# A change to a kernel

A Trainium2 kernel in Tile. Each change is traced through the code before it is run; then its result is given, and at the end why.

## The inputs

From the reference program:

~~~python
D_MODEL = 2048
BATCH = 1
SEQ = 256
DEPTH = 2
N_MIXERS = 2
N_GDN_LAYERS = (DEPTH + 1) // 2
N_DSA_LAYERS = DEPTH // 2
GDN_QK_HEADS = 16
GDN_V_HEADS = 32
GDN_DK = 128
GDN_DV = 128
GDN_CONV = 4
GDN_CHUNK = 64
GDN_QK_W = GDN_QK_HEADS * GDN_DK
GDN_V_W = GDN_V_HEADS * GDN_DV
GDN_IN_W = 2 * GDN_QK_W + 2 * GDN_V_W + 2 * GDN_V_HEADS
DSA_HEADS = 16
DSA_KV_HEADS = 4
DSA_GROUP = DSA_HEADS // DSA_KV_HEADS
DSA_DH = 128
IDX_HEADS = 16
IDX_DIM = 128
TOPK_MAX = 256
Q_BLOCK = 128
DSA_IN_W = DSA_HEADS * DSA_DH + 2 * DSA_KV_HEADS * DSA_DH + IDX_HEADS * IDX_DIM + IDX_DIM + IDX_HEADS
N_BUCKETS = 32
MAX_DISTANCE = 128
D_FF = 5120
FFN_CONV = 3
PLE_DIM = 256
DN_ALPHA = (2.0 * DEPTH) ** 0.25
DN_BETA = (8.0 * DEPTH) ** -0.25
LN_EPS = 1e-5
RMS_EPS = 1e-6
kernel_name = "hybrid_gdn_dsa_convglu_deepnorm"
~~~

The reference program's inputs, by name, type and shape:

~~~text
x: float32 [1, 256, 2048]
p: float32 [2, 1, 256, 256]
gdn_w_in: float32 [1, 2048, 12352]
gdn_conv_w: float32 [1, 4, 8192]
gdn_a_log: float32 [1, 32]
gdn_dt_bias: float32 [1, 32]
gdn_norm_g: float32 [1, 128]
gdn_w_o: float32 [1, 4096, 2048]
dsa_w_in: float32 [1, 2048, 5264]
dsa_kidx_ln_g: float32 [1, 128]
dsa_kidx_ln_b: float32 [1, 128]
dsa_w_o: float32 [1, 2048, 2048]
rel_bias: float32 [32, 16]
ln1_g: float32 [2, 2048]
ln1_b: float32 [2, 2048]
ffn_w_gate: float32 [2, 2048, 5120]
ffn_w_up: float32 [2, 2048, 5120]
ffn_conv_w: float32 [2, 3, 5120]
ffn_w_down: float32 [2, 5120, 2048]
ln2_g: float32 [2, 2048]
ln2_b: float32 [2, 2048]
ple_w_proj: float32 [2, 256, 2048]
ple_w_gate: float32 [2, 2048, 2048]
~~~

## The kernel

This version passes the check below. Parts that the changes do not touch are left out, as marked.

~~~python
import math
from contextlib import ExitStack
import numpy as np
import concourse.bass as bass
from concourse import mybir
F32 = mybir.dt.float32
F32R = mybir.dt.float32r
I32 = mybir.dt.int32
AF = mybir.ActivationFunctionType
ALU = mybir.AluOpType
PSUM = bass.MemoryType.PSUM
DRAM = bass.MemoryType.DRAM
P = 128
S = 256
D = 2048
KT = D // P
D_FF = 5120
ALPHA = 4.0 ** 0.25
LN_EPS = 1e-5
RMS_EPS = 1e-6
BIG = 3.0e38
SENT = -3.4e38
NR = 383
W_AHEAD = 1000
C_IDENT, C_TRI, C_QMIN, C_CMIN, C_CAUSAL, C_XINIT, C_ONES = 0, 128, 256, 384, 512, 640, 896
N_CONST = 1024
def constants():
# ... lines 28 to 43 left out
    b = np.where(d < 16, d, np.minimum(large, 31))
    return c, (np.arange(32)[:, None] == b[None, :]).astype(np.float32)
def bcast(ap, n, axis):
    dims = [list(x) for x in ap.ap]
    dims.insert(axis, [0, n])
    return bass.AP(tensor=ap.tensor, offset=ap.offset, ap=dims)
class Trunk:
    def __init__(self, nc, tc, ctx, t):
        self.nc, self.tc, self.t = nc, tc, t
        pool = lambda **k: ctx.enter_context(tc.tile_pool(**k))
        self.const = pool(name="const", bufs=1)
        self.hl = pool(name="hl", bufs=3)
# ... lines 56 to 58 left out
        self.wp = pool(name="wp", bufs=3, side="right")
        self.mm = pool(name="mm", bufs=4, space=PSUM)
        self.sp = pool(name="sp", bufs=2, space=PSUM)
        self.dr = pool(name="dr", bufs=2, space=DRAM)
        self.ident = self.const.tile([P, P], F32, tag="ident", name="ident")
        nc.sync.dma_start(out=self.ident, in_=t["cst"][:, C_IDENT:C_IDENT + P])
        cst = self.cst = self.cp.tile([P, N_CONST - P], F32, tag="cst", name="cst")
        self.tri = cst[:, C_TRI - P:C_TRI - P + P]
# ... lines 67 to 71 left out
        self.xT = self.xtp.tile([P, KT, 2, S], F32R, tag="xT", name="xT")
        self.behind, self.first = [], ()
    def after(self, ins, to, sync=False):
        kind = mybir.DependencyClass.Sync if sync else mybir.DependencyClass.NoSync
        self.tc.add_manual_dep(ins.ins, to.ins.name, mybir.DependencyInfo(kind, mybir.DependencyReason.DATA),
                               reason="order")
    def weights(self, src, rows, nk, *cols):
        nc = self.nc
        shape = [P, nk, sum(n for _, n in cols)]
        raw = self.wp.tile(shape, F32, tag="raw", name="raw")
        o = 0
        for c0, n in cols:
            nc.sync.dma_start(out=raw[:, :, o:o + n],
                              in_=src[rows:rows + nk * P, c0:c0 + n].rearrange("(k p) n -> p k n", p=P))
            o += n
        hi = self.hl.tile(shape, F32R, tag="hi", name="hi")
        lo = self.hl.tile(shape, F32R, tag="lo", name="lo")
        with self.tc.high_priority(offset=W_AHEAD):
            act = nc.scalar.activation(hi, raw, AF.Copy)
            ins = nc.vector.tensor_tensor(lo, raw, hi.bitcast(F32), op=ALU.subtract)
        if self.behind:
            self.after(ins, self.behind.pop())
        if self.first:
            for y, to in zip((act, ins), self.first):
                self.after(y, to)
            self.first = ()
        return hi, lo
    def gemm_t_steps(self, src, c0, n, x, done, kt=KT):
        nc = self.nc
        for c in range(c0, c0 + n, 256):
            w = min(256, c0 + n - c)
            nt = [(o, min(P, w - o)) for o in range(0, w, P)]
            ps = [self.mm.tile([P, 512], F32, tag="mm", name="mm_ps") for _ in nt]
            nk = 1024 // w
            for k0 in range(0, kt, nk):
                hi, lo = self.weights(src, k0 * P, nk, (c, w))
                for k in range(nk):
                    for (o, m), q in zip(nt, ps):
                        nc.tensor.matmul(q[:m, :], hi[:, k, o:o + m], x[:, k0 + k].rearrange("p a b -> p (a b)"),
                                         start=k0 + k == 0, stop=False)
                for k in range(nk):
                    for (o, m), q in zip(nt, ps):
                        self.tail = nc.tensor.matmul(q[:m, S:], lo[:, k, o:o + m], x[:, k0 + k, 0, :],
                                                     start=False, stop=k0 + k == kt - 1)
                if k0 + nk < kt:
                    yield
            for (o, m), q in zip(nt, ps):
                done((c - c0 + o) // P, q[:m, :])
            yield
    def gemm_steps(self, src, c0, n, x, kt, done, also=()):
        nc = self.nc
        cols = ((c0, n), *also)
        n = sum(m for _, m in cols)
        ps = [self.mm.tile([P, 512], F32, tag="mm", name="b_ps") for _ in range(2)]
        nk = min(1 << (1024 // n).bit_length() - 1, kt)
        for k0 in range(0, kt, nk):
            m = min(nk, kt - k0)
            hi, lo = self.weights(src, k0 * P, m, *cols)
            for halves in (range(2),) if k0 + m < kt else ((0,), (1,)):
                for k in range(m):
                    for a in halves:
# ... lines 133 to 135 left out
                for k in range(m):
                    for a in halves:
                        self.last = nc.tensor.matmul(ps[a][:, :n], x(k0 + k)[:, 0, a * P:(a + 1) * P], lo[:, k, :],
                                                     start=False, stop=k0 + k == kt - 1)
                if k0 + m == kt:
                    done(a, ps[a][:, :n])
            yield
    def parted(self, pool, name, n):
        a = self.big.tile([P, 32, 2, S], F32R, tag="big", name=name + "A")
        b = pool.tile([P, n - 32, 2, S], F32R, tag=name + "B", name=name + "B") if n > 32 else None
        return lambda k: a[:, k] if k < 32 else b[:, k - 32]
    @staticmethod
    def go_(*steps):
        steps = list(steps)
        while steps:
            steps = [g for g in steps if next(g, steps) is not steps]
    def gemm_t(self, *args):
        self.go_(self.gemm_t_steps(*args))
    def gemm(self, *args):
        self.go_(self.gemm_steps(*args))
    def fold(self, pool, out, ps):
        nc = self.nc
        m = ps.shape[0]
        t = pool.tile([P, S], F32, tag="fold", name="fold", bufs=2)
        nc.scalar.activation(t[:m], ps[:, S:], AF.Copy)
        nc.vector.tensor_tensor(out, ps[:, :S], t[:m], op=ALU.add)
    def split(self, hi, lo, src):
        return (self.nc.scalar.activation(hi, src, AF.Copy),
                self.nc.vector.tensor_tensor(lo, src, hi.bitcast(F32), op=ALU.subtract))
    def to_xT(self, xT, x, a, k0, to=None):
        ps = self.sp.tile([P, 4, P], F32, tag="sp", name="t_ps")
        for k in range(4):
            self.turned = self.nc.tensor.transpose(ps[:, k], x[:, k * P:(k + 1) * P], self.ident)
            if to is not None:
                self.after(self.turned, to)
        return self.split(xT[:, k0:k0 + 4, 0, a * P:(a + 1) * P], xT[:, k0:k0 + 4, 1, a * P:(a + 1) * P], ps)
    def rows(self, pool, src, n, tag, bufs=1, start=None):
        r = pool.tile([P, n], F32, tag=tag, name=tag, bufs=bufs)
        ins = self.nc.gpsimd.dma_start(out=r, in_=bass.AP(tensor=src.tensor, offset=src.offset, ap=[[0, P], [1, n]]))
        if start is not None:
            self.after(ins, start, sync=True)
        return r
    def columns(self, pool, srcs, tag):
        nc = self.nc
        n = sum(x.shape[0] for x in srcs)
        r = pool.tile([n, P], F32, tag=tag + "_r", name=tag + "_r")
# ... lines 182 to 185 left out
        ps = self.sp.tile([P, n], F32, tag="sp", name="col_ps")
        nc.tensor.transpose(ps, r, self.ident[:n, :n])
        c = pool.tile([P, n], F32, tag=tag, name=tag)
        nc.vector.tensor_copy(c, ps)
        return c
    def residual(self, xb, ps, st):
        self.nc.vector.scalar_tensor_tensor(xb, xb, ALPHA, ps, op0=ALU.mult, op1=ALU.add)
        self.nc.vector.bn_stats(st, xb)
    def moments(self, pool, st, eps):
        nc = self.nc
        mv = pool.tile([P, 2], F32, tag="mv", name="mv", bufs=4)
        nc.vector.bn_aggr(mv, st)
        nc.vector.tensor_scalar(mv[:, 1:2], mv[:, 1:2], eps, None, op0=ALU.add)
        return mv[:, 0:1], self.rsqrt(pool, mv[:, 1:2], 1)
    def rsqrt(self, pool, z, n):
        nc = self.nc
        y = pool.tile([P, n], F32, tag=f"rs{n}", name=f"rs{n}", bufs=4)
        t = pool.tile([P, n], F32, tag=f"rt{n}", name=f"rt{n}", bufs=2)
# ... lines 204 to 207 left out
        for _ in range(3):
            nc.vector.tensor_tensor(t, y, y, op=ALU.mult)
            nc.vector.tensor_tensor(t, t, z, op=ALU.mult)
            nc.vector.scalar_tensor_tensor(y, t, 1.5, y, op0=ALU.add, op1=ALU.mult)
        return y
    def layer_norm(self, pool, st, g, b, gb, copies):
        nc, x, xT = self.nc, self.x, self.xT
        with self.tc.high_priority():
            mv = pool.tile([P, 2, 2], F32, tag="lmv", name="lmv")
            z = pool.tile([P, 2], F32, tag="lz", name="lz")
# ... lines 218 to 221 left out
            nm = pool.tile([P, 1], F32, tag="lnm", name="lnm")
            nc.vector.scalar_tensor_tensor(nm, mv[:, 1, 0:1], -1.0, r[:, 1:2], op0=ALU.mult, op1=ALU.mult)
            parts = []
            for k0 in range(0, KT, 2):
                n = 2 if k0 < 4 else 0 if k0 % 4 else 4
                if n:
                    x0, x1 = (x[:, a, k0 * P:(k0 + n) * P] for a in range(2))
                    dve = nc.vector.tensor_scalar(x0, x0, mv[:, 0, 0:1], r[:, 0:1], op0=ALU.subtract, op1=ALU.mult)
                    act = nc.scalar.activation(x1, x1, AF.Identity, scale=r[:, 1:2], bias=nm)
                    if k0 >= 4:
                        self.after(act, parts[k0 // 4 - 1])
                    if not k0:
                        self.behind = [dve] * 2
                        for c in copies:
                            self.after(c, act)
                ps = self.sp.tile([P, 2, S], F32, tag="bk" if k0 % 4 else "sp", name="n_ps")
# ... lines 238 to 242 left out
                xb = pool.tile([P, 2, S], F32, tag="xb", name="xb", bufs=2)
                for k in range(2):
                    gk, bk = gb[:, k0 + k:k0 + k + 1], gb[:, KT + k0 + k:KT + k0 + k + 1]
                    ins = nc.scalar.activation(xb[:, k], ps[:, k], AF.Identity, scale=gk, bias=bk)
                parts.append(ins)
                hi, lo = (xT[:, k0:k0 + 2, j] for j in range(2))
                nc.vector.tensor_copy(hi, xb)
                nc.vector.tensor_tensor(lo, xb, hi.bitcast(F32), op=ALU.subtract)
        def affine(pool, nb, start, bufs=1):
            cs = slice(nb * 512, (nb + 1) * 512)
            gr, br = (self.rows(pool, r[cs], 512, k, bufs, start) for r, k in ((g, "lng"), (b, "lnb")))
            def apply():
                for a in range(2):
                    nc.vector.tensor_tensor(x[:, a, cs], x[:, a, cs], gr, op=ALU.mult)
                    nc.vector.tensor_tensor(x[:, a, cs], x[:, a, cs], br, op=ALU.add)
            return apply
        return affine
    def gdn_gates(self, pool, w, gk):
        nc, t = self.nc, self.t
        ab, dt, al, gr = w[:64, 0:S], w[:, 256:288], w[:, 288:320], w[:64, 320:448]
        self.gemm_t(t["gdn_w_in"], 12288, 64, self.xT, lambda n, ps: self.fold(pool, ab, ps))
        self.after(nc.scalar.activation(al, al, AF.Exp), self.halves[0])
        ps = self.sp.tile([P, 2, 64], F32, tag="sp", name="ab_ps")
        for a in range(2):
            nc.tensor.transpose(ps[:, a], ab[:, a * P:(a + 1) * P], self.ident[:64, :64])
        x, e, s, s2, q, g = (
            w[:, o:o + 64].rearrange("p (a h) -> p a h", a=2) for o in range(448, 832, 64))
        nc.vector.tensor_tensor(x, ps[:, :, 0:32], bcast(dt, 2, 1), op=ALU.add)
        nc.vector.scalar_tensor_tensor(e, x, -1.0, x, op0=ALU.mult, op1=ALU.max)
        nc.scalar.activation(e, e, AF.Exp, scale=-1.0)
        nc.vector.tensor_scalar(s, e, 2.0, None, op0=ALU.add)
        nc.vector.reciprocal(s, s)
        nc.vector.tensor_tensor(s, s, e, op=ALU.mult)
        nc.vector.tensor_tensor(s2, s, s, op=ALU.mult)
        nc.vector.tensor_scalar(q, s2, 1.0 / 17, None, op0=ALU.mult)
        for m in (15, 13, 11, 9, 7, 5, 3):
            nc.vector.scalar_tensor_tensor(q, q, 1.0 / m, s2, op0=ALU.add, op1=ALU.mult)
        nc.vector.scalar_tensor_tensor(q, q, 1.0, s, op0=ALU.add, op1=ALU.mult)
        nc.vector.tensor_scalar(x, x, 0.0, None, op0=ALU.max)
        nc.vector.scalar_tensor_tensor(x, q, 2.0, x, op0=ALU.mult, op1=ALU.add)
        nc.vector.scalar_tensor_tensor(g, x, -1.0, bcast(al, 2, 1), op0=ALU.mult, op1=ALU.mult)
        self.beta = gk.tile([P, 2, 32], F32, tag="beta", name="beta")
        nc.scalar.activation(self.beta, ps[:, :, 32:64], AF.Exp, scale=-1.0)
        nc.vector.tensor_scalar(self.beta, self.beta, 1.0, None, op0=ALU.add)
        nc.vector.reciprocal(self.beta, self.beta)
        self.gc = gk.tile([P, 2, 32], F32, tag="gc", name="gc")
        self.gout = gk.tile([P, 32], F32, tag="go", name="go")
        g64 = g.rearrange("p a h -> p (a h)")
        pc = self.sp.tile([P, 256], F32, tag="sp", name="gc_ps")
        nc.tensor.matmul(pc[:, 0:64], self.tri, g64, start=True, stop=True)
        nc.tensor.matmul(pc[:, 64:96], self.ones, g[:, 0], start=True, stop=True)
        nc.tensor.matmul(pc[:64, 128:256], g64, self.tri, start=True, stop=True)
        nc.vector.tensor_copy(self.gc.rearrange("p a h -> p (a h)"), pc[:, 0:64])
        nc.vector.tensor_tensor(self.gout, pc[:, 64:96], self.gc[:, 0], op=ALU.subtract)
        nc.vector.tensor_copy(gr, pc[:64, 128:256])
        self.grow = self.dr.tile([64, P], F32, tag="grow", name="grow", bufs=1)
        nc.gpsimd.dma_start(out=self.grow, in_=gr)
    def gdn(self, ahead):
        nc, tc, t = self.nc, self.tc, self.t
        oT = self.oT = self.big.tile([P, 32, 2, S], F32R, tag="big", name="oT")
        with tc.tile_pool(name="gk", bufs=1) as gk, tc.tile_pool(name="gw", bufs=1) as pool:
            cw = gk.tile([P, 4, 64], F32, tag="cw", name="cw")
            ng = gk.tile([P, 1], F32, tag="ng", name="ng")
            xs = [pool.tile([P, 2, 512], F32, tag=k, name="x_in") for k in ("v", "vt", "zs", "u")]
            cr = pool.tile([64, 4, P], F32, tag="ld", name="cr")
            w = pool.tile([P, 1024], F32, tag="L", name="gates")
            def load(nb, to=None):
                for a in range(2):
                    nc.sync.dma_start(out=xs[nb][:, a], in_=t["x"][a * P:(a + 1) * P, nb * 512:(nb + 1) * 512])
                for a in range(2):
                    self.halves = self.to_xT(self.xT, xs[nb][:, a], a, nb * 4, to)
                later = {0: [(w[:, 256 + 32 * i:288 + 32 * i], bass.AP(tensor=t[k].tensor, offset=t[k].offset,
                                                                       ap=[[0, P], [1, 32]]))
                             for i, k in enumerate(("gdn_dt_bias", "gdn_a_log"))],
                         1: [(cr, t["gdn_conv_w"].rearrange("k (n c) -> n k c", c=P)), (self.cst, t["cst"][:, P:]),
                             (ng, t["gdn_norm_g"].rearrange("(p o) -> p o", o=1))]}.get(nb, ())
                for out, src in later:
                    self.after(nc.gpsimd.dma_start(out=out, in_=src), self.turned, sync=True)
            def taps(to):
                nc.gpsimd.tensor_scalar(ng, ng, 0.5, None, op0=ALU.mult)
                ps = self.sp.tile([P, 4, 64], F32, tag="sp", name="cw_ps")
                for k in range(4):
                    self.after(nc.tensor.transpose(ps[:, k], cr[:, k], self.ident[:64, :64]), to)
                nc.vector.tensor_copy(cw, ps)
            self.gdn_groups(pool, gk, cw, ng, oT, load, taps, lambda: self.gdn_gates(pool, w, gk), ahead)
    def gdn_groups(self, pool, gk, cw, ng, oT, load, taps, gates, ahead):
        nc, t = self.nc, self.t
        w_in = t["gdn_w_in"]
        pm = pool.tile([P, 8, P], F32, tag="pm", name="pm")
        nc.gpsimd.memset(pm, 0.0)
        W = pool.tile([P, 2, 4, P], F32, tag="W", name="W")
        nc.gpsimd.memset(W, 0.0)
        pads = [pool.tile([P, 3 + S], F32, tag=f"pd{i}", name=f"pd{i}") for i in range(2)]
        for pd in pads:
            nc.gpsimd.memset(pd[:, 0:3], 0.0)
        h4 = range(4)
        five = lambda ap: ap.rearrange("p (j r) t -> p j r t", r=2)
        def conv(n0, out):
            def done(n, ps):
                pd = pads[n % 2]
                self.fold(pool, pd[:, 3:], ps)
                ac = pool.tile([P, S], F32, tag="ac", name="ac", bufs=2)
                w = cw[:, :, n0 + n]
                nc.scalar.activation(ac, pd[:, 3:], AF.Identity, scale=w[:, 3:4])
                for k in (2, 1, 0):
                    nc.vector.scalar_tensor_tensor(ac, pd[:, k:k + S], w[:, k:k + 1], ac, op0=ALU.mult, op1=ALU.add)
                o = out(n)
                nc.scalar.activation(o, ac, AF.Tanh, scale=0.5)
                nc.vector.scalar_tensor_tensor(o, o, 1.0, ac, op0=ALU.add, op1=ALU.mult)
            return done
        def decays(s):
            g = s["g"]
            dm = s["qd"] = pool.tile([P, 2, 4, P], F32, tag="qd", name="qd", bufs=2)
            nc.sync.dma_start(out=dm, in_=bass.AP(tensor=self.grow.tensor, offset=self.grow.offset + 4 * g * P,
                                                    ap=[[0, P], [32 * P, 2], [1, 4 * P]]))
            do = s["qo"] = pool.tile([P, 4, P], F32, tag="qo", name="qo", bufs=2)
            L = s["L"] = pool.tile([P, 2, 4, P], F32, tag="L", name="L")
            for h in h4:
                nc.scalar.activation(do[:, h], dm[:, 1, h], AF.Exp, bias=self.gout[:, 4 * g + h:4 * g + h + 1])
            for a in range(2):
                for h in h4:
                    gc = self.gc[:, a, 4 * g + h:4 * g + h + 1]
                    nc.vector.tensor_scalar(L[:, a, h], dm[:, a, h], gc, 0.0, op0=ALU.subtract, op1=ALU.max)
                    nc.vector.scalar_tensor_tensor(dm[:, a, h], dm[:, a, h], gc, self.qmin, op0=ALU.subtract, op1=ALU.min)
                nc.scalar.activation(L[:, a], L[:, a], AF.Exp, scale=-1.0)
                nc.scalar.activation(dm[:, a], dm[:, a], AF.Exp)
        def keys(g, rest=()):
            s = {"g": g}
            q = s["q"] = pool.tile([P, 2, S], F32, tag="q", name="q")
            k = s["k"] = pool.tile([P, 2, S], F32, tag="k", name="k")
            steps = (self.gemm_t_steps(w_in, 2048 + 256 * g, 256, self.xT, conv(16 + 2 * g, lambda n: k[:, n])),
                     self.gemm_t_steps(w_in, 256 * g, 256, self.xT, conv(2 * g, lambda n: q[:, n])))
            if not g:
                for nb in range(4):
                    load(nb, self.tail if nb else None)
                    if nb:
                        next(steps[1])
                    if nb == 3:
                        taps(self.tail)
                    self.first = self.halves
                    next(steps[0])
                next(steps[1])
                gates()
            for x in steps:
                for _ in x:
                    if rest:
                        rest.pop(0)()
            return s
        def sums(s):
            g = s["g"]
            pss = self.sp.tile([P, 8], F32, tag="sp", name="ss_ps")
            for i, y in enumerate((s["k"], s["q"])):
                sq = pool.tile([P, 2, S], F32, tag="y0", name="sq")
                nc.scalar.activation(sq, y, AF.Square)
                for h in range(2):
                    for a in range(2):
                        nc.tensor.matmul(pss[:, 4 * i + 2 * h + a:][:, 0:1], sq[:, h, a * P:(a + 1) * P],
                                         self.ones[:, 0:1], start=True, stop=True)
            small = lambda tag, *shape: pool.tile([P, *shape], F32, tag=tag, name=tag, bufs=2)
# ... lines 402 to 407 left out
            nc.vector.tensor_scalar(wq.rearrange("p h a -> p (h a)"), ss[:, 4:8], RMS_EPS * 128.0, None, op0=ALU.mult)
            jar = lambda ap: bcast(ap.rearrange("p (j a) -> p a j", a=2), 2, 3)
            beta = self.beta[:, :, 4 * g:4 * g + 4].rearrange("p a (j r) -> p a j r", r=2)
            nc.vector.tensor_tensor(c, beta, jar(ik), op=ALU.mult)
# ... lines 412 to 414 left out
        def blocks(s):
            g, q, k, c, dm, L = (s[x] for x in ("g", "q", "k", "c", "qd", "L"))
            def gram(y):
                p1 = self.sp.tile([P, 2, S], F32, tag="sp", name="g1_ps")
                p2 = self.sp.tile([P, 2, P], F32, tag="sp", name="g2_ps")
                for j in range(2):
                    nc.tensor.matmul(p1[:, j], k[:, j, 0:P], y[:, j], start=True, stop=True)
                    nc.tensor.matmul(p2[:, j], k[:, j, P:S], y[:, j, P:S], start=True, stop=True)
                return p1, p2
            p1, p2 = gram(k)
            for a, ps in enumerate((p1, p2)):
                for h in h4:
                    nc.vector.scalar_tensor_tensor(L[:, a, h], ps[:, h // 2, 0:P], c[:, a, h // 2, h % 2:h % 2 + 1],
                                                   L[:, a, h], op0=ALU.mult, op1=ALU.mult)
            lt = self.dr.tile([8, 4, 32, 32], F32, tag="lt", name="lt")
            for b in range(4):
                nc.sync.dma_start(out=lt[:, b].rearrange("q i j -> i q j"),
                                    in_=L[32 * b:32 * b + 32, :, :, 32 * b:32 * b + 32].rearrange("p a h j -> p (a h) j"))
            ld = s["ld"] = pool.tile([P, 32, 32], F32, tag="ld", name="ld")
            nc.sync.dma_start(out=ld, in_=bass.AP(tensor=lt.tensor, offset=lt.offset, ap=[[0, 4], [1024, 32], [1, 1024]]))
            n21 = s["n21"] = pool.tile([P, 4, P], F32, tag="n21", name="n21", bufs=2)
            nc.vector.tensor_tensor(five(n21), bcast(p1[:, :, P:S], 2, 2), five(s["qo"]), op=ALU.mult)
            p1, p2 = gram(q)
            for a, ps in enumerate((p1, p2)):
                nc.vector.tensor_tensor(five(dm[:, a]), bcast(ps[:, :, 0:P], 2, 2), five(dm[:, a]), op=ALU.mult)
            nc.vector.tensor_tensor(five(s["qo"]), bcast(p1[:, :, P:S], 2, 2), five(s["qo"]), op=ALU.mult)
        def substitute(s):
            ld = s["ld"]
            xi = pool.tile([P, 8, 32], F32, tag="xi", name="xi", bufs=2)
            tmp = pool.tile([P, 8, 32], F32, tag="xt", name="xt", bufs=2)
            nc.gpsimd.tensor_copy(xi, self.xinit.rearrange("p (c j) -> p c j", c=8))
            for i in range(31):
                w, m = 31 - i, i // 4 + 1
                nc.gpsimd.tensor_tensor(tmp[:, :m, :w], bcast(ld[:, i + 1:, i], m, 1),
                                        xi[:, :m, i:i + 1].to_broadcast([P, m, w]), op=ALU.mult)
                nc.gpsimd.tensor_tensor(xi[:, :m, i + 1:], xi[:, :m, i + 1:], tmp[:, :m, :w], op=ALU.subtract)
            tt = s["tt"] = self.dr.tile([8, 4, 8, 4, 32], F32, tag="tt", name="tt")
            for e in range(4):
                nc.gpsimd.dma_start(out=tt[:, :, :, e].rearrange("q b c j -> (q b) c j"), in_=xi[32 * e:32 * e + 32])
        def mul(lhs, rhs, ps=None, start=None):
            ps = ps if ps is not None else self.sp.tile([P, 4, P], F32, tag="bk", name="s_ps")
            for h in h4:
                ins = nc.tensor.matmul(ps[:, h], lhs[:, h], rhs[:, h], start=True, stop=True)
                if start is not None and not h:
                    self.after(ins, start, sync=True)
            return ps
        def inverses(s):
            for b in range(4):
                nc.gpsimd.dma_start(out=pm[32 * b:32 * b + 32, :, 32 * b:32 * b + 32],
                                    in_=s["tt"][:, b].rearrange("q c e j -> (c e) q j"))
            for a in range(2):
                ps = self.sp.tile([P, 4, 96], F32, tag="bk", name="w_ps")
                mul(s["L"][:, a], pm[:, 4 * a:4 * a + 4, 32:], ps)
                for b in (1, 2, 3):
                    nc.scalar.activation(W[:32 * b, a, :, 32 * b:32 * b + 32], ps[:32 * b, :, 32 * b - 32:32 * b], AF.Copy)
        def values(s):
            g, sv = s["g"], s["sv"]
            v = pool.tile([P, 4, S], F32, tag="v", name="v")
            self.gemm_t(w_in, 4096 + 512 * g, 512, self.xT, conv(32 + 4 * g, lambda n: v[:, n]))
            vt = s["vt"] = pool.tile([P, 2, 4, P], F32, tag="vt", name="vt")
            def turn(a):
                ps = self.sp.tile([P, 4, P], F32, tag="sp", name="v_ps")
                for h in h4:
                    nc.tensor.transpose(ps[:, h], v[:, h, a * P:(a + 1) * P], self.ident)
                for h in h4:
                    nc.scalar.activation(vt[:, a, h], ps[:, h], AF.Identity, scale=sv[:, a, h // 2, h % 2:h % 2 + 1])
            return [lambda: turn(0), lambda: turn(1)]
        def zgate(s, rest):
            zs = s["zs"] = pool.tile([P, 2, 512], F32, tag="zs", name="zs")
            def done(a, ps):
                nc.scalar.activation(zs[:, a], ps, AF.Tanh, scale=0.5)
                nc.vector.scalar_tensor_tensor(zs[:, a], zs[:, a], 1.0, ps, op0=ALU.add, op1=ALU.mult)
            for j, _ in enumerate(self.gemm_steps(w_in, 8192 + 512 * s["g"], 512, lambda k: self.xT[:, k], KT, done)):
                if j > 2 and rest:
                    rest.pop(0)()
        def solve(s):
            vt = s["vt"]
            u = s["u"] = pool.tile([P, 2, 4, P], F32, tag="u", name="u")
            for a in range(2):
                rhs = vt[:, a]
                if a:
                    ps = mul(s["n21"], u[:, 0])
                    for h in h4:
                        ins = nc.vector.scalar_tensor_tensor(rhs[:, h], ps[:, h], s["nc1"][:, h:h + 1], rhs[:, h],
                                                             op0=ALU.mult, op1=ALU.add)
                y0 = pool.tile([P, 4, P], F32, tag="y0", name="y0")
                nc.scalar.activation(y0, mul(pm[:, 4 * a:4 * a + 4], rhs, start=ins if a else None), AF.Copy)
                y = y0
                for i in range(3):
                    ps = mul(W[:, a], y)
                    y = u[:, a] if i == 2 else pool.tile([P, 4, P], F32, tag="y", name="y", bufs=2)
                    nc.vector.tensor_tensor(y, y0, ps, op=ALU.subtract)
        def outputs(s):
            g, u = s["g"], s["u"]
            ss = pool.tile([P, 2, 2, 2], F32, tag="oss", name="oss", bufs=2)
            f = pool.tile([P, 2, 2, 2], F32, tag="of", name="of", bufs=2)
            parts = []
            for a in range(2):
                ps = self.sp.tile([P, 4, P], F32, tag="bk", name="o_ps")
                for h in h4:
                    if a:
                        nc.tensor.matmul(ps[:, h], s["qo"][:, h], u[:, 0, h], start=True, stop=False)
                    nc.tensor.matmul(ps[:, h], s["qd"][:, a, h], u[:, a, h], start=not a, stop=True)
                sq = pool.tile([P, P], F32, tag="sqs", name="sqs")
                for h in h4:
                    nc.scalar.activation(sq, ps[:, h], AF.Square, accum_out=ss[:, a, h // 2, h % 2:h % 2 + 1])
                nc.vector.scalar_tensor_tensor(f[:, a], ss[:, a], 1.0 / 128, bcast(s["wq"][:, :, a], 2, 2),
# ... lines 522 to 524 left out
            def gate(a):
                ot = pool.tile([P, 4, P], F32, tag="y", name="ot", bufs=2)
                for h in h4:
                    ins = nc.vector.scalar_tensor_tensor(ot[:, h], parts[a][:, h], fa[:, 4 * a + h:4 * a + h + 1],
                                                         s["zs"][:, a, h * P:(h + 1) * P], op0=ALU.mult, op1=ALU.mult)
                def turn():
                    ps = self.sp.tile([P, 4, P], F32, tag="bk", name="ot_ps")
                    for h in h4:
                        t = nc.tensor.transpose(ps[:, h], ot[:, h], self.ident)
                        if not h:
                            self.after(t, ins, sync=True)
                    hi = oT[:, 4 * g:4 * g + 4, 0, a * P:(a + 1) * P]
                    lo = oT[:, 4 * g:4 * g + 4, 1, a * P:(a + 1) * P]
                    nc.scalar.activation(hi, ps, AF.Identity, scale=ng)
                    nc.vector.scalar_tensor_tensor(lo, ps, ng, hi.bitcast(F32), op0=ALU.mult, op1=ALU.subtract)
                return turn
            return [gate(a) for a in range(2)]
        def front(s):
            decays(s)
            sums(s)
            blocks(s)
# ... lines 546 to 548 left out
        for g in range(8):
            s = n
            rest += values(s)
            if g:
                zgate(s, rest)
                rest = []
            else:
                zgate(s, [])
            if g < 7:
                n = keys(g + 1, rest)
            else:
                ahead()
            inverses(s)
            if g < 7:
# ... lines 563 to 568 left out
    BLOCKS = ((0, 512), (512, 512), (1024, 512), (1536, 512))
    def project_steps(self, src, h, kt, i):
        c, n = self.BLOCKS[i]
        done = lambda a, ps: self.residual(self.x[:, a, c:c + n], ps, self.st[:, a, i])
        return self.gemm_steps(src, c, n, h, kt, done)
    def project(self, pool, src, h, kt, g, b, prepare, side=1, begun=None):
        blocks = self.BLOCKS
        st = self.st = pool.tile([P, 2, len(blocks), 6], F32, tag="st", name="st")
        steps = lambda i: self.project_steps(src, h, kt, i)
        self.go_(*(begun or [steps(i) for i in range(side)]))
        gb = self.columns(pool, [r.rearrange("(k p) -> k p", p=P) for r in (g, b)], "gb")
        fill = prepare()
        for i in range(side, len(blocks) - 1):
            self.go_(steps(i))
        last = steps(len(blocks) - 1)
        for _ in range(kt // 2 - 1):
            next(last)
        with self.tc.high_priority():
            self.go_(last)
        return self.layer_norm(pool, st, g, b, gb, fill()[-2:])
    def ffn(self, i, affine):
        nc, tc, t = self.nc, self.tc, self.t
        with tc.tile_pool(name="hp", bufs=1) as hp, tc.tile_pool(name="fp", bufs=1) as pool:
            NF = D_FF // P
            hT = self.parted(hp, "hT", NF)
            cw = self.fcw
            gates = {}
            pads = [pool.tile([P, 2 + S], F32, tag=f"fpd{i}", name=f"fpd{i}") for i in range(2)]
            for pd in pads:
                nc.gpsimd.memset(pd[:, 0:2], 0.0)
            def gate(n, ps):
                pd = pads[n % 2]
                self.fold(pool, pd[:, 2:], ps)
                ac = gates[n] = pool.tile([P, S], F32, tag="fac", name="fac", bufs=3)
                nc.scalar.activation(ac, pd[:, 2:], AF.Identity, scale=cw[:, 2, n:n + 1])
                for k in (1, 0):
                    nc.vector.scalar_tensor_tensor(ac, pd[:, k:k + S], cw[:, k, n:n + 1], ac,
                                                   op0=ALU.mult, op1=ALU.add)
                self.mark = nc.scalar.activation(ac, ac, AF.Silu)
            def up(n, ps):
                h = pool.tile([P, S], F32, tag="fh", name="fh", bufs=2)
                self.fold(pool, h, ps)
                nc.vector.tensor_tensor(h, h, gates[n], op=ALU.mult)
                self.split(hT(n)[:, 0], hT(n)[:, 1], h)
            distances = self.distances(pool) if not i else iter(())
            for n in range(0, NF, 2):
                steps = (self.gemm_t_steps(t["ffn_w_gate"][i], n * P, 256, self.xT, lambda m, ps: gate(n + m, ps)),
                         self.gemm_t_steps(t["ffn_w_up"][i], n * P, 256, self.xT, lambda m, ps: up(n + m, ps)))
                if n:
                    for x in steps:
                        self.go_(x)
                else:
                    self.go_(*steps)
                if n % 4 == 0:
                    next(distances, None)
                if n in (6, 14, 22, 30):
                    affine(pool, n // 8, self.mark)()
            return self.project(pool, t["ffn_w_down"][i], hT, NF, t["ln2_g"][i], t["ln2_b"][i], lambda: self.fill)
    def prepare(self, i, pool):
        nc, t = self.nc, self.t
        cw = self.columns(pool, [t["ffn_conv_w"][i, k].rearrange("(n c) -> n c", c=P) for k in range(3)], "fcw")
        self.fcw = cw.rearrange("p (k n) -> p k n", k=3)
        pw = self.pw = pool.tile([P, 2, D], F32, tag="pw", name="pw")
        pt = pw[:, 0, D - 512:].rearrange("p (a d) -> p a d", a=2)
        nc.gpsimd.dma_start(out=pt, in_=t["p"][i, 0].rearrange("(a q) d -> q a d", q=P))
        pT = pool.tile([P, 2, 2, S], F32R, tag="pT", name="pT")
        ps = self.sp.tile([P, 2, 2, P], F32, tag="sp", name="p_ps")
# ... lines 636 to 640 left out
        def fill():
            ins = []
            for _ in range(2):
                nb = left.pop(0)
                self.gemm(t["ple_w_proj"][i], nb * 512, 512, lambda k: pT[:, k], 2, lambda a, ps: ins.append(
                    nc.scalar.activation(pw[:, a, nb * 512:(nb + 1) * 512], ps, AF.Copy)))
            return ins
        self.fill = fill
        return fill
    def ple(self, i, affine, xT=None, out=None):
        nc, tc, t, x = self.nc, self.tc, self.t, self.x
        rest = []
        def turn():
            if rest:
                rest.pop(0)()
        with tc.tile_pool(name="pp", bufs=1) as pool:
            def done(nb):
                cs = slice(nb * 512, (nb + 1) * 512)
                def f(a, ps):
                    s = pool.tile([P, 512], F32, tag="sg", name="sg", bufs=2)
                    nc.scalar.activation(s, ps, AF.Sigmoid)
                    nc.vector.tensor_tensor(s, s, self.pw[:, a, cs], op=ALU.mult)
                    nc.vector.tensor_tensor(x[:, a, cs], x[:, a, cs], s, op=ALU.add)
                    if out is not None:
                        nc.sync.dma_start(out=out[0, a * P:(a + 1) * P, cs], in_=x[:, a, cs])
                    if xT is not None:
                        rest.append(lambda: self.to_xT(xT, x[:, a, cs], a, nb * 4))
                return f
            steps = [self.gemm_steps(t["ple_w_gate"][i], nb * 512, 512, lambda k: self.xT[:, k], KT, done(nb))
                     for nb in range(4)]
            loaded = []
            for j in range(6):
                for g in steps[:2]:
                    next(g)
                if j < 4:
                    loaded.append(affine(pool, j, self.last, 4))
                if j >= 2:
                    loaded.pop(0)()
            self.go_(steps[0])
            self.go_(steps[1])
            for g in steps[2:]:
                for j, _ in enumerate(g):
                    if 0 < j < 7:
                        turn()
        return turn
    def distances(self, pool):
        nc, t = self.nc, self.t
        rb = pool.tile([32, 16], F32, tag="rb", name="rb")
        nc.gpsimd.dma_start(out=rb, in_=t["rel_bias"])
        oh = pool.tile([32, NR], F32, tag="xb", name="oh", bufs=2)
        nc.gpsimd.dma_start(out=oh, in_=t["onehot"])
        yield
        ps = self.sp.tile([16, NR], F32, tag="sp", name="f_ps")
        nc.tensor.matmul(ps, rb, oh, start=True, stop=True)
        fs = pool.tile([16, NR], F32, tag="xb", name="fs", bufs=2)
        nc.vector.tensor_copy(fs, ps)
        fd = self.dr.tile([16, NR], F32, tag="fd", name="fd", bufs=1)
        nc.gpsimd.dma_start(out=fd, in_=fs)
        R = 16 * NR
        fx = self.fx = self.dr.tile([P, R + 1], F32, tag="fx", name="fx", bufs=1)
        for o in range(0, R, R // 8):
            yield
            ins = nc.gpsimd.dma_start(out=fx[:, o:o + R // 8], in_=bass.AP(tensor=fd.tensor, offset=fd.offset + o,
                                                                           ap=[[0, P], [1, R // 8]]))
            self.after(ins, self.mark, sync=True)
    def dsa(self, pool, xT, oT, rest):
        nc, tc, t = self.nc, self.tc, self.t
# ... lines 708 to 710 left out
        wi = pool.tile([P, 2, 16], F32, tag="wi", name="wi")
        kiT = pool.tile([P, S], F32, tag="kiT", name="kiT")
        ki = pool.tile([P, 2, P + 16], F32, tag="ki", name="ki")
        v = pool.tile([P, 2, 512], F32, tag="vv", name="vv")
        NI, NV = P + 16, 184
        def keys_values(a, ps):
            nc.scalar.activation(ki[:, a], ps[:, :NI], AF.Copy)
            nc.scalar.activation(v[:, a, :NV], ps[:, NI:], AF.Copy)
        def keys():
            mv = pool.tile([P, 2, 2], F32, tag="kmv", name="kmv")
            z = pool.tile([P, 2], F32, tag="kz", name="kz")
            for a in range(2):
                st = pool.tile([P, 6], F32, tag="kst", name="kst", bufs=2)
# ... lines 724 to 732 left out
        def turn():
            pt = self.sp.tile([P, 2, P], F32, tag="sp", name="ki_ps")
            for a in range(2):
                nc.tensor.transpose(pt[:, a], ki[:, a, :P], self.ident)
            nc.vector.tensor_copy(kiT, pt.rearrange("p a s -> p (a s)"))
        sc = [pool.tile([P, span[a]], F32, tag=f"sc{a}", name=f"sc{a}") for a in range(2)]
        first = []
        def index(h, ps):
            qi = pool.tile([P, S], F32, tag="qi", name="qi", bufs=2)
            self.fold(pool, qi, ps)
            if h > 1:
                score(h, qi)
            else:
                first.append(qi)
        def score(h, qi):
            p2 = self.sp.tile([P, 3 * P], F32, tag="sp", name="sc_ps")
            parts = (p2[:, 0:P], p2[:, P:])
            for a in range(2):
                nc.tensor.matmul(parts[a], qi[:, a * P:(a + 1) * P], kiT[:, :span[a]], start=True, stop=True)
            rl = pool.tile([P, 3 * P], F32, tag="rl", name="rl", bufs=2)
            self.mark = nc.scalar.activation(rl, p2, AF.Relu)
            for a, r in enumerate((rl[:, 0:P], rl[:, P:])):
                if h:
                    nc.vector.scalar_tensor_tensor(sc[a], r, wi[:, a, h:h + 1], sc[a], op0=ALU.mult, op1=ALU.add)
                else:
                    nc.vector.tensor_scalar(sc[a], r, wi[:, a, 0:1], None, op0=ALU.mult)
        steps = (self.gemm_steps(w_in, 5120, NI, lambda k: xT[:, k], KT, keys_values, ((2560, NV),)),
                 self.gemm_t_steps(w_in, 3072, 256, xT, index))
        next(steps[1])
        for _ in range(2):
# ... lines 763 to 766 left out
        bias = [pool.tile([P, 16, span[a]], F32, tag=f"bias{a}", name=f"bias{a}") for a in range(2)]
        def scores(n, ps):
            index(n + 2, ps)
            if n < 8:
                a, h = n // 4, n % 4 * 4
                ins = nc.gpsimd.dma_start(out=bias[a][:, h:h + 4],
                                          in_=bass.AP(tensor=fx.tensor, offset=fx.offset + 255 - P * a + NR * h,
                                                      ap=[[R, P], [NR, 4], [1, span[a]]]))
                self.after(ins, self.mark, sync=True)
# ... lines 776 to 778 left out
        for _ in range(6):
# ... lines 780 to 785 left out
        for a in range(2):
            dg = sc[a][:, span[a] - P:]
            nc.vector.tensor_tensor(dg, dg, self.cmin, op=ALU.min)
            for i in range(8):
                m8 = pool.tile([P, 8], F32, tag="m8", name="m8", bufs=2)
# ... lines 791 to 797 left out
        kT = pool.tile([P, 4, S], F32, tag="kT", name="kT")
        self.gemm_t(w_in, 2048, 512, xT, lambda n, ps: self.fold(pool, kT[:, n], ps))
        def attend(h, ps):
            j = h // 4
            q = pool.tile([P, S], F32, tag="qq", name="qq", bufs=2)
            self.fold(pool, q, ps)
            lg = self.sp.tile([P, 3 * P], F32, tag="sp", name="lg_ps")
            pr = pool.tile([P, 3 * P], F32, tag="pr", name="pr", bufs=2)
            sl = (slice(0, P), slice(P, 3 * P))
            sm = pool.tile([P, 4], F32, tag="sm", name="sm", bufs=2)
# ... lines 808 to 817 left out
            tp = self.sp.tile([P, 3, P], F32, tag="bk", name="tp_ps")
            for m in range(3):
                nc.tensor.transpose(tp[:, m], pr[:, m * P:(m + 1) * P], self.ident)
            pT = pool.tile([P, 3, P], F32, tag="prT", name="prT", bufs=2)
            nc.scalar.activation(pT, tp, AF.Copy)
            po = self.sp.tile([P, S], F32, tag="bk", name="po_ps")
# ... lines 824 to 829 left out
    def run(self, out):
        nc, tc, t = self.nc, self.tc, self.t
        begun = [self.project_steps(t["gdn_w_o"], lambda k: self.oT[:, k], 32, i) for i in range(2)]
        def ahead():
            for _ in range(4):
                for g in begun:
                    next(g)
        self.gdn(ahead)
        xp = tc.alloc_tile_pool(name="xp", bufs=1, side="right")
        x = self.x = xp.tile([P, 2, D], F32, tag="x", name="x")
        nc.sync.dma_start(out=x, in_=t["x"].rearrange("(a q) d -> q a d", q=P))
        pp = tc.alloc_tile_pool(name="pw0", bufs=1, side="right")
        with tc.tile_pool(name="l1", bufs=1) as pool:
# ... lines 843 to 845 left out
        big = self.big.tile([P, 32, 2, S], F32R, tag="big", name="xT2")
        xT, aT = big[:, :16], big[:, 16:]
        rest = self.ple(0, affine, xT=xT)
        pp.release()
        with tc.tile_pool(name="da", bufs=1) as pool:
            self.dsa(pool, xT, aT, rest)
        pp = tc.alloc_tile_pool(name="pw1", bufs=1, side="right")
        with tc.tile_pool(name="l1", bufs=1) as pool:
# ... lines 854 to 859 left out
_SQUEEZE = ("x", "gdn_w_in", "gdn_conv_w", "gdn_a_log", "gdn_dt_bias", "gdn_norm_g", "gdn_w_o",
            "dsa_w_in", "dsa_kidx_ln_g", "dsa_kidx_ln_b", "dsa_w_o")
_KEEP = ("p", "rel_bias", "ln1_g", "ln1_b", "ln2_g", "ln2_b", "ffn_w_gate", "ffn_w_up", "ffn_conv_w",
         "ffn_w_down", "ple_w_proj", "ple_w_gate")
def kernel(**inputs):
# ... lines 865 to 874 left out
    for n, a in host.items():
        arrays[f"in_{n}"] = a
        t[n] = nc.dram_tensor(f"in_{n}", a.shape, mybir.dt.from_np(a.dtype), kind="ExternalInput").ap()
    out = nc.dram_tensor("out_0", (1, S, D), F32, kind="ExternalOutput").ap()
# ... lines 879 to 883 left out
~~~

## The check

Each version is built for the chip and then run in the instruction-level simulator with its race detector on. The run must end, and the outputs must be finite and agree with the reference within bounds. A version can fail by a data race, a semaphore race, a deadlock, NaN or inf, wrong values, a read of memory that it has not written, or a refusal by the build. The simulator fills memory that was never written with NaN and refuses most reads of bytes that still belong to an earlier tile. Tile gives a tile its slot at its first write; tiles of one tag take their slots in the order in which the code first writes them, while other ready work may be reordered; a deadlock over slots is found when the kernel is built. The race detector takes semaphore waits and drains, with what follows from them, as order. Queue order serves between TensorE's matmuls and transposes, except in the row-tile case below; on another engine it does not order a compute instruction's write after an earlier compute instruction's read, whatever the distance. It also counts as data races, when nothing orders them, two engines on one PSUM bank and 32-partition quadrant, reads included; two matmuls from different row tiles of one tiling mode into one bank and quadrant; and two Pool instructions in which different Q7 cores both read or both write the same 16 partitions, the cores being counted from each operand's start partition. A wait on an engine's compute instruction covers its earlier compute instructions. Most reads of SBUF or PSUM bytes last written under another tensor's name are refused, padding included.

## Change 1, to the kernel above

~~~diff
--- before.py
+++ after.py
@@ -96,13 +96,13 @@
                 self.after(y, to)
             self.first = ()
         return hi, lo
-    def gemm_t_steps(self, src, c0, n, x, done, kt=KT):
+    def gemm_t_steps(self, src, c0, n, x, done, kt=KT, most=KT):
         nc = self.nc
         for c in range(c0, c0 + n, 256):
             w = min(256, c0 + n - c)
             nt = [(o, min(P, w - o)) for o in range(0, w, P)]
             ps = [self.mm.tile([P, 512], F32, tag="mm", name="mm_ps") for _ in nt]
-            nk = 1024 // w
+            nk = min(1024 // w, most)
             for k0 in range(0, kt, nk):
                 hi, lo = self.weights(src, k0 * P, nk, (c, w))
                 for k in range(nk):
@@ -257,10 +257,13 @@
                     nc.vector.tensor_tensor(x[:, a, cs], x[:, a, cs], br, op=ALU.add)
             return apply
         return affine
-    def gdn_gates(self, pool, w, gk):
+    def gates_steps(self, pool, w):
+        return self.gemm_t_steps(self.t["gdn_w_in"], 12288, 64, self.xT,
+                                 lambda n, ps: self.fold(pool, w[:64, 0:S], ps), most=4)
+    def gdn_gates(self, pool, w, gk, steps):
         nc, t = self.nc, self.t
         ab, dt, al, gr = w[:64, 0:S], w[:, 256:288], w[:, 288:320], w[:64, 320:448]
-        self.gemm_t(t["gdn_w_in"], 12288, 64, self.xT, lambda n, ps: self.fold(pool, ab, ps))
+        self.go_(steps)
         self.after(nc.scalar.activation(al, al, AF.Exp), self.halves[0])
         ps = self.sp.tile([P, 2, 64], F32, tag="sp", name="ab_ps")
         for a in range(2):
@@ -324,8 +327,9 @@
                 for k in range(4):
                     self.after(nc.tensor.transpose(ps[:, k], cr[:, k], self.ident[:64, :64]), to)
                 nc.vector.tensor_copy(cw, ps)
-            self.gdn_groups(pool, gk, cw, ng, oT, load, taps, lambda: self.gdn_gates(pool, w, gk), ahead)
-    def gdn_groups(self, pool, gk, cw, ng, oT, load, taps, gates, ahead):
+            self.gdn_groups(pool, gk, cw, ng, oT, load, taps, self.gates_steps(pool, w),
+                            lambda steps: self.gdn_gates(pool, w, gk, steps), ahead)
+    def gdn_groups(self, pool, gk, cw, ng, oT, load, taps, gsteps, gates, ahead):
         nc, t = self.nc, self.t
         w_in = t["gdn_w_in"]
         pm = pool.tile([P, 8, P], F32, tag="pm", name="pm")
@@ -381,8 +385,9 @@
                         taps(self.tail)
                     self.first = self.halves
                     next(steps[0])
-                next(steps[1])
-                gates()
+                    if nb < 3:
+                        next(gsteps)
+                gates(gsteps)
             for x in steps:
                 for _ in x:
                     if rest:
@@ -431,7 +436,9 @@
                 nc.sync.dma_start(out=lt[:, b].rearrange("q i j -> i q j"),
                                     in_=L[32 * b:32 * b + 32, :, :, 32 * b:32 * b + 32].rearrange("p a h j -> p (a h) j"))
             ld = s["ld"] = pool.tile([P, 32, 32], F32, tag="ld", name="ld")
-            nc.sync.dma_start(out=ld, in_=bass.AP(tensor=lt.tensor, offset=lt.offset, ap=[[0, 4], [1024, 32], [1, 1024]]))
+            for e in h4:
+                nc.sync.dma_start(out=ld[32 * e:32 * e + 32], in_=bass.AP(tensor=lt.tensor, offset=lt.offset,
+                                                                          ap=[[1024, 32], [1, 1024]]))
             n21 = s["n21"] = pool.tile([P, 4, P], F32, tag="n21", name="n21", bufs=2)
             nc.vector.tensor_tensor(five(n21), bcast(p1[:, :, P:S], 2, 2), five(s["qo"]), op=ALU.mult)
             p1, p2 = gram(q)
~~~

### Trace

1. The hunks, in order.
 - `gemm_t_steps` gains `most=KT`, and `nk` becomes `min(1024 // w, most)`. Touches tags `mm`, `raw`, `hi`, `lo`.
 - `gates_steps` is new: a generator over 64 columns from 12288 with `most=4`, folding into `w[:64, 0:S]`. `gdn_gates` takes `steps` and runs `self.go_(steps)`.
 - `gdn` passes the generator and a one-argument lambda; `gdn_groups` gains `gsteps`.
 - `keys`, group 0: after `next(steps[0])` comes `next(gsteps)` for nb 0, 1, 2. The `next(steps[1])` before `gates` is removed, and `gates(gsteps)` follows the loop.
 - `blocks`: the single DMA into `ld` becomes four, each on 32 partitions.

2. The `most` argument. For w = 256, `1024 // 256` = 4, and min(4, 16) = 4, as before. For w = 64 with no cap it was 16, so one trip covered kt = 16. With `most=4` the trips are k0 = 0, 4, 8, 12. The weight shape becomes [128, 4, 64], smaller than the [128, 4, 256] that shares its tags. 16 divides evenly by 4, so no row beyond 2048 is read. The start flag is set at k = 0 only, and stop at k = 15 only, in the lo pass. This hunk closes by its arithmetic.

3. Does the gate generator cover every k exactly once? Three `next(gsteps)` calls run k0 = 0, 4, 8, each ending at `if k0 + nk < kt: yield`. `go_` then calls `next` on it: k0 = 12, `done`, yield, and a later call ends it. At trip nb, the x^T rows 4nb..4nb+3 have been written by `load(nb, ...)` through `to_xT(self.xT, ..., nb * 4, to)`. The gate trip k0 = 4nb reads just those. For k0 = 12, `load(3)` precedes it. The data order holds.

4. `self.first` and `self.tail`. `self.first = self.halves` is set before `next(steps[0])`, whose `weights` consumes it and resets it to `()`, so the gate weights get no such edge. `self.tail` at the next `load` is now the last lo matmul of the gate trip, an instruction earlier in the code. These edges point backwards in code order and by themselves form no loop.

5. The `mm` slots. `self.mm = pool(name="mm", bufs=4, space=PSUM)`. Every `gemm_t_steps` column pass calls `self.mm.tile(..., tag="mm", ...)` once per 128 columns. In the old loop, group 0 had two tiles for keys (K0, K1) and two for queries (Q0, Q1). `gates()` came after the final `next(steps[1])`, so its tile G came fifth, when all four could drain. What is the order of first writes now?
 - nb = 0: `next(steps[0])` writes K0, K1; `next(gsteps)` writes G.
 - nb = 1: `if nb: next(steps[1])` writes Q0, then Q1.
 That is K0, K1, G, Q0, Q1: five tiles on four slots. Q1 must wait until one earlier tile is released.

6. When can any be released? K0 and K1 are read by `done`, the `conv` fold, after k0 = 12 of `steps[0]`, which belongs to nb = 3. G is folded after its own k0 = 12, inside `gates(gsteps)` after the loop. Q0 is folded after k0 = 12 of `steps[1]`, now in the loop after `gates`. So Q1's first matmul waits for a fold whose matmuls come later in the code. Could the scheduler still run those later matmuls ahead of Q1's? Other ready work may be reordered, so that alone does not decide; the weights must be followed.

7. The weight slots. `self.hl = pool(name="hl", bufs=3)`, with one `hi` and one `lo` per call to `weights`. The calls in code order:
 - w0: keys k0 = 0
 - w1: gates k0 = 0
 - w2: queries k0 = 0
 - w3: keys k0 = 4
 - w4: gates k0 = 4
 - w5: queries k0 = 4
 - w6: keys k0 = 8
 - w7: gates k0 = 8
 - w8: queries k0 = 8
 - w9: keys k0 = 12
 - w10: gates k0 = 12
 - w11: queries k0 = 12
 w0 and w1 are released by matmuls into K0, K1 and G, all of which hold slots. So w3 and w4 can be filled and used, and then released. w2 is read by `nc.tensor.matmul(q[:m, :], hi[:, k, o:o + m], ...)` for both Q0 and Q1, so its release needs the matmuls into Q1.

8. Is there a way past w2? With w0 and w1's slots reused by w3 and w4, and those two drained, w5 can take one of their slots if slots come free in any order. Step 7 must not assume strict rotation. Counting with free slots in any order: w2 holds one slot throughout, leaving two for w3, w4, w5 and later. w5's matmuls write Q0 and Q1: its Q1 matmuls come behind Q1's first write, since they accumulate onto that tile, so w5 is also held. Then w6, w7 pass through the one remaining slot, in turn: their matmuls target K0, K1 and G. w8 is the third query weight set: it takes the last slot and is held too, waiting for Q1. Now w2, w5, w8 occupy all three `hi` slots, and all three `lo` slots.

9. Who needs the next slot? w9, keys k0 = 12. Its `hi` is first written by the ACT copy, and tiles of one tag are first written in the order the code writes them, so w9 cannot go before w8. w9 waits for one of w2, w5, w8; each waits for Q1's slot; Q1 waits for the release of K0, K1, G or Q0. K0 and K1 need w9. G needs w10, and Q0 needs w11, both behind w9 in the tag order. The cycle closes under free choice of slots as well as under rotation, where w5 already sticks on w2. `high_priority(offset=W_AHEAD)` changes priority only and adds no slot.

10. Does another source of PSUM slots exist? `sp` is a separate pool with bufs=2 for tags `sp` and `bk`, 2 + 2 banks beside `mm`'s four. The Trainium skill gives 8 banks of 2 KiB per partition, and each `[P, 512]` F32 tile is one whole bank, so `mm` holds exactly the four that `bufs` names.

11. The four `ld` DMAs. `lt` is [8, 4, 32, 32], so 32 rows of 1024 elements. Each piece reads 32 × 1024 = 32768 elements into `ld[32 * e:32 * e + 32]`, 32 × 32 × 32 = 32768. Starts 0, 32, 64, 96 cover all 128 partitions, as the former zero-stride dimension did. All `lt` writes are tracked before the reads. The values are equal to the old ones.

12. The buffer `w`. The gate fold writes `w[:64, 0:256]`, disjoint from the loaded columns 256..319, and `done` runs in `gates` as before. Removing `next(steps[1])` moves the last query trip into `for x in steps`, which runs both generators to their ends, so nothing is skipped.

13. Weighing. The numerical content and the new DMAs hold. The fifth simultaneous `mm` tile, with the held query weight sets filling the three-slot `hi`/`lo` rings, gives a cycle independent of timing, and it should be met while the kernel is built. `__init__` is partly left out, but the `mm` and `hl` pool lines are printed. The forecast is a deadlock over slots.

Verdict before the run: it deadlocks (chance of passing: 3 in 100).

### Result

The version deadlocked.

~~~text
DeadlockException: Deadlock detected!
Tile mm_ps_187 (needed by I-195, InstMatmult from kernel.py::110) is waiting for a slot of tag 'mm' of pool 'mm' (bufs=4); all of that tag's slots are held by mm_ps_128, mm_ps_129, mm_ps_152, mm_ps_186.
Tile xi_2349 (needed by I-2351, InstTensorCopy from kernel.py::452) is waiting for a slot of tag 'xi' (without tag= or offset=, a tile's tag is its name) of pool 'gw' (bufs=2); all of that tag's slots are held by xi_1413, xi_607.
Tile hi_367 (needed by I-369, InstActivation from kernel.py::90) is waiting for a slot of tag 'hi' (without tag= or offset=, a tile's tag is its name) of pool 'hl' (bufs=3); all of that tag's slots are held by hi_190, hi_264, hi_338.
Tile raw_680 (needed by I-681, InstDMACopy from kernel.py::84) is waiting for a slot of tag 'raw' (without tag= or offset=, a tile's tag is its name) of pool 'wp' (bufs=3); all of that tag's slots are held by raw_365, raw_407, raw_462.
If the tiles on a line above must be live at the same time, raise bufs= for their tag or give some of them another tag.
  line 886, in kernel: with tile.TileContext(nc) as tc, ExitStack() as ctx:
~~~

## Trying a fix

Steps 5 to 9 found it: mm_ps_187 is Q1; mm_ps_128, mm_ps_129, mm_ps_152 and mm_ps_186 are K0, K1, G and Q0. hi_190, hi_264 and hi_338 are w2, w5 and w8, blocking hi_367, w9. G needs a bank outside `mm`; tag `bk` has idle ones.

~~~diff
--- before.py
+++ after.py
@@ -97,10 +97,11 @@
             self.first = ()
         return hi, lo
-    def gemm_t_steps(self, src, c0, n, x, done, kt=KT, most=KT):
+    def gemm_t_steps(self, src, c0, n, x, done, kt=KT, most=KT, banks=None):
         nc = self.nc
+        pool, tag = banks or (self.mm, "mm")
         for c in range(c0, c0 + n, 256):
             w = min(256, c0 + n - c)
             nt = [(o, min(P, w - o)) for o in range(0, w, P)]
-            ps = [self.mm.tile([P, 512], F32, tag="mm", name="mm_ps") for _ in nt]
+            ps = [pool.tile([P, 512], F32, tag=tag, name="mm_ps") for _ in nt]
             nk = min(1024 // w, most)
             for k0 in range(0, kt, nk):
@@ -260,5 +261,5 @@
     def gates_steps(self, pool, w):
         return self.gemm_t_steps(self.t["gdn_w_in"], 12288, 64, self.xT,
-                                 lambda n, ps: self.fold(pool, w[:64, 0:S], ps), most=4)
+                                 lambda n, ps: self.fold(pool, w[:64, 0:S], ps), most=4, banks=(self.sp, "bk"))
     def gdn_gates(self, pool, w, gk, steps):
         nc, t = self.nc, self.t
~~~

K0, K1, Q0 and Q1 now fill the four `mm` slots exactly, so w2, w5 and w8 can be used and released. G takes one of two `bk` slots until its fold; its [P, 512] F32 tile is one bank, so the total stays at eight. The first printed `bk` user after it is `inverses`. Left-out lines 546 to 548, or an order fault hidden by the deadlock, remain the risk; both look small. Chance of passing: 84 in 100.

The patched version passed the check.

The run confirms that with the gate sum in a `bk` bank the version builds and agrees with the reference; it was not run on a chip. For the check the patch cures the fault. It keeps every hunk of the change and adds no ordering edge; one of two `bk` slots is taken until the gate fold. That lines 546 to 548 leave room was a guess. The `ld` split was not tested alone.

## Why change 1 failed

The rule that decides the case comes from the check: tiles of one tag are first written in code order, so later weight sets cannot pass the one that waits, while a tile keeps its slot until its last use. Before the change, `gates()` came after the final `next(steps[1])`. The key and query sums were then complete, and the fifth `mm` tile could wait for their folds.

On a chip. The build stops while the instructions are being ordered, so no program exists and nothing reaches a chip.

The trace in hindsight. The forecast was right. Step 5 decided it by counting "five tiles on four slots"; steps 7 to 9 turned the wait into a cycle by following the weight sets. Step 6 rightly kept open whether reordering could escape, and the result settles that it could not. The verdict did not rest on left-out lines. The closings of steps 11 and 12, on the four `ld` DMAs and the moved query trip, are supported by the patched version, which keeps both edits and passed.

To carry over. When a change interleaves another accumulation with generators already in progress, count the PSUM tiles open together against `bufs`, then follow which weight slots the blocked matmuls hold and whether the trip that frees a bank needs one of them.
